# A change to a kernel

A Trainium2 kernel in Tile. Each change is traced through the code before it is run; then its result is given, and at the end why.

## The inputs

From the reference program:

~~~python
D_MODEL = 1024
BATCH = 1
SEQ = 256
DEPTH = 2
CHUNK = 64
N_MIXERS = 2
MIX_WIDTH = D_MODEL // 2
SGU_CHUNK = 128
SGU_HEADS = 4
SGU_HEAD_DIM = MIX_WIDTH // SGU_HEADS
CONV_WIDTH = 3
N_MEM = 256
XA_HEADS = 4
XA_HEAD_DIM = MIX_WIDTH // XA_HEADS
N_EXPERTS = 16
N_GROUPS = 4
GROUP_SIZE = N_EXPERTS // N_GROUPS
TOP_K = 2
D_EXPERT = D_MODEL // 2
N_A = (DEPTH + 1) // 2
N_B = DEPTH // 2
ALPHA = (2 * DEPTH) ** 0.25
BETA = (8 * DEPTH) ** -0.25
LN_EPS = 1e-5
GLA_HEADS = 4
GLA_DK = 64
GLA_DV = 128
GLA_GATE_RANK = 16
GLA_GATE_TEMP = 16.0
GLA_CHUNK = 64
DIFF_HEADS = 4
DIFF_DK = 64
DIFF_DV = 128
N_BUCKETS = 32
MAX_DISTANCE = 128
MLA_HEADS = 16
MLA_Q_LORA = 256
MLA_KV_LORA = 128
MLA_NOPE = 64
MLA_ROPE = 32
MLA_DV = 64
ROPE_THETA = 10000.0
D_FF = 2816
N_EXPERTS_2 = 8
Q_BLOCK = 128
DEEPNORM_ALPHA = (2 * DEPTH) ** 0.25
DEEPNORM_BETA = (8 * DEPTH) ** -0.25
N_EVEN = (DEPTH + 1) // 2
N_ODD = DEPTH // 2
EVEN_IN = sum(EVEN_IN_WIDTHS)
ODD_OUT = MLA_HEADS * MLA_DV
def setup_inputs(seed=0):
    out = dict(first_inputs(seed))
    for name, value in second_inputs(seed + 1).items():
        if name != "x":
            out[name + "_2"] = value
    return out
def setup_inputs(seed=0):
    import zlib
    import numpy as np
    out = dict(_drawn_inputs(seed))
    spreads = {}
    factors = {'sgu_ln_g': 3.819,
     'sgu_b': 3.033,
     'gla_gate_up_2': 2.756,
     'gla_gate_bias_2': 5.897,
     'gla_norm_gain_2': 8.0,
     'diff_norm_gain_2': 8.0,
     'mla_q_norm_gain_2': 8.0,
     'mla_kv_norm_gain_2': 8.0}
    for name, (base, spread) in spreads.items():
        noise = np.random.default_rng([zlib.crc32(name.encode()), seed]).standard_normal(out[name].shape)
        drawn = base * np.exp(spread * noise) if base else spread * noise
        out[name] = jnp.asarray(drawn.astype(out[name].dtype))
    for name, factor in factors.items():
        out[name] = (out[name] * factor).astype(out[name].dtype)
    return out
~~~

## The kernel

This version passes the check below. Parts that the changes do not touch are left out, as marked.

~~~python
from contextlib import ExitStack
import numpy as np
import concourse.bass as bass
import concourse.tile as tile
from concourse import mybir
from concourse._compat import with_exitstack
F32 = mybir.dt.float32
F32R = mybir.dt.float32r
BF = mybir.dt.bfloat16
I32 = mybir.dt.int32
AF = mybir.ActivationFunctionType
OP = mybir.AluOpType
AX = mybir.AxisListType
ET = mybir.EngineType
PSUM = bass.MemoryType.PSUM
DRAM = bass.MemoryType.DRAM
D = 1024
T = 256
ALPHA = 4.0 ** 0.25
E1, F1, CAP1 = 16, 512, 64
E2, F2, CAP2 = 8, 2816, 128
NSL = F2 // 256
N_RAW, N_HL = 12, 6
WARM0, WARM = 30, 24
# ... lines 25 to 31 stand in the diff
    0, 128, 256, 384, 512, 640, 672, 673, 674, 678, 686)
C_N = 687
P_GLA, P_DIFF, P_Q, P_KV, P_CONV, P_LAM, P_N = 0, 1, 2, 4, 5, 17, 21
def half(i, n=128):
    return slice(i * n, i * n + n)
class Stream:
    def __init__(self, k, chunks, ahead=1, limit=None, room=None):
        self.k, self.chunks, self.ahead = k, chunks, ahead
        self.p_raw, self.p_hl, self.small = room or k.p_raw, k.p_hl, room is not None
        self.loaded, self.done, self.pos, self.pool, self.deep = 0, 0, 0, [], 0
        self.raw, self.ready, self.room = [], [], {}
        self.limit = len(chunks) if limit is None else limit
    def load(self, upto, parts=1):
        k = self.k
        while self.loaded < min(upto, len(self.chunks)):
            src, halves, whole = self.chunks[self.loaded]
            if whole == "narrow":
                raw = k.p_c.tile([128, int(1024 * halves)], F32, name="narrow")
            elif whole == "hl":
                raw = self.p_hl.tile([128, int(1024 * halves)], F32, name="whl", tag="whl")
            else:
                raw = self.p_raw.tile([128, int(1024 * halves)], F32, name="raw", tag="raw")
# ... lines 54 to 57 left out
            self.raw.append((raw, halves, whole))
            self.loaded += 1
    def _split(self):
        k, nc = self.k, self.k.nc
        if self.small:
            src, halves, whole = self.chunks[self.done]
        else:
            self.load(self.done + 1)
# ... lines 66 to 72 stand in the diff
                r = self.p_raw.tile([128, 1024], F32, name="raw", tag="raw")
# ... lines 74 to 79 stand in the diff
            hl = room[h] if room else self.p_hl.tile([128, 2, 1024], F32R, name="whl", tag="whl")
            hi, lo = hl[:, 0, :n], hl[:, 1, :n]
            nc.scalar.activation(hi, r, AF.Copy)
# ... lines 83 to 96 stand in the diff
        return out
    def prepare(self, n):
        while self.done < min(self.pos + n, self.limit):
            self._split()
    def allow(self, limit):
        self.limit = limit
class Banks:
    def __init__(self, k, banks, pool=None, tags=None):
        self.k, self.banks, self.pool, self.tags, self.n = k, banks, pool, tags, 0
    def tile(self, shape, dt, name, tag=None):
        if self.pool is not None and tag not in self.tags:
            return self.pool.tile(shape, dt, name=name, tag=tag)
        self.n += 1
        return self.k.p_ps.tile(shape, dt, name=name, tag=f"b{self.banks[self.n % len(self.banks)]}")
class Begin:
    def __init__(self, k, stream, limit=None):
        self.k, self.stream, self.limit = k, stream, limit
    def allow(self):
        if self.limit is not None:
# ... lines 116 to 119 left out
    def more(self):
        self.w.append(self.stream.get(256, ahead=0))
    def mul(self, xt, t, which=(0, 1)):
# ... lines 123 to 137 left out
        self.low, self.all = low, all
# ... lines 139 to 152 left out
    def __init__(self, k, stream, mt, form, dst, limit=None):
# ... lines 154 to 170 left out
class Kern:
    def __init__(self, ctx, tc, a, upto):
        self.ctx, self.tc, self.nc, self.a, self.upto = ctx, tc, tc.nc, a, upto
        nc = self.nc
        def pool(name, bufs, **kw):
            return ctx.enter_context(tc.tile_pool(name=name, bufs=bufs, **kw))
        self.p_c = pool("const", 1)
# ... lines 178 to 180 left out
        self.p_xt = pool("xt", 1)
# ... lines 182 to 192 left out
        self.ident = c[:, C_ID:C_ID + 128]
        self.ones = c[:, C_ONES:C_ONES + 128]
        self.iota = c[:, C_IOTA:C_IOTA + 128]
# ... lines 196 to 199 left out
        src = a["rb"]
# ... lines 201 to 210 left out
        self.nc.vector.tensor_tensor(lo, src, hi, op=OP.subtract)
    def warm(self, n, src=None):
        src = self.bf if src is None else src
        ps = self.p_ps.tile([128, 256], F32, name="warm", tag="b3")
# ... lines 215 to 220 left out
        for i, ((sh, sl), (mh, ml)) in enumerate(pairs):
# ... lines 222 to 231 left out
    def quad(self, out, jobs, start=True, stop=True):
        for i, (x, *w) in enumerate(jobs):
            for c in range(4):
                self.mm(out[half(c, 32)], x, w[c], start and i == 0, stop and i == len(jobs) - 1)
    def slot_out(self, room, ps, gate):
        yh, yl = room
        self.nc.scalar.activation(yh, ps, AF.Copy, scale=gate)
        self.nc.vector.scalar_tensor_tensor(yl, ps, gate, yh, op0=OP.mult, op1=OP.subtract)
        return yh, yl
    def rows(self, x, k, s=slice(None)):
        return x[0][:, k, s], None if x[1] is None else x[1][:, k, s]
    def lin_a(self, w, xt, ps, t, order=None):
        self.mm3(ps, [(self.rows(xt, k, half(t)), w[k]) for k in (order or range(len(w)))])
    def lin_b(self, w, xt, ps, nb=2):
# ... lines 246 to 248 left out
    def new_xt(self):
        xh = self.p_xt.tile([128, 8, 256], F32R, name="xh", tag="xh")
        xl = self.p_xt.tile([128, 8, 256], F32R, name="xl", tag="xl")
        return xh, xl
    def xt_room(self, h):
        return self.p_xt.tile([128, 2, 1024], F32R, name=f"room{h}", tag="xh" if h == 0 else "xl")
    def raw_room(self, h):
        return self.p_raw.tile([128, 2, 1024], F32R, name=f"room{h}", tag="raw")
    def load_act(self, src, xt, stream=None):
        raw = self.p_raw.tile([128, 8, 256], F32, name="xraw", tag="raw")
# ... lines 259 to 268 left out
        src = self.a["lnp"]
# ... lines 270 to 314 left out
        held = {}
# ... lines 316 to 339 left out
    def out_proj(self, stream, cat, x, pp, ln, room, begin, order=None, free=False):
# ... lines 341 to 360 left out
        ms, xt = {}, []
# ... lines 362 to 380 left out
    def ln_banks(self, pre, src, gb, pp, begin=None, add=None):
# ... lines 382 to 415 left out
        xt = self.new_xt()
# ... lines 417 to 423 left out
        nc.vector.tensor_reduce(nm, src, axis=AX.X, op=OP.max, negate=True)
# ... lines 425 to 436 left out
        ps = pp.tile([128, 2, 256], F32, name="sc", tag="at")
# ... lines 438 to 453 left out
        ps = {}
# ... lines 455 to 477 left out
    def proj(self, stream, xt, pp, form, dst, j, func=AF.Copy):
        ps = pp.tile([128, 2, 256], F32, name="zps", tag="mm")
# ... lines 480 to 503 left out
        src = a["sgu_gb"]
# ... lines 505 to 610 left out
    def logits(self, stream, xt, pool, pp, n, tag, between=None):
        ps = pp.tile([128, 256], F32, name="rps", tag="mm")
        self.narrow(stream, [x.bitcast(F32) for x in xt], ps, 4)
# ... lines 614 to 618 left out
        ps = pp.tile([128, 2, n], F32, name="rpt", tag="mm")
# ... lines 620 to 630 left out
        nc.vector.tensor_reduce(m, vals, axis=AX.X, op=OP.max)
# ... lines 632 to 635 left out
        nc.vector.tensor_reduce(k, oh, axis=AX.X, op=OP.max)
# ... lines 637 to 642 left out
        ps = pp.tile([128, 3, n], F32, name="posps", tag="mm")
        st, on = self.bf[:, 0:128], self.bf[:, 128:256]
# ... lines 645 to 649 left out
        pm = pool.tile([128, 2, n], F32, name="pm")
        nc.vector.scalar_tensor_tensor(pm, ps[:, 0:2, :], 1.0, mask, op0=OP.add, op1=OP.mult)
        nc.vector.tensor_scalar(pm, pm, -1.0, None, op0=OP.add)
        cnt = pool.tile([128, n], F32, name="cnt")
        nc.vector.tensor_copy(cnt, ps[:, 2, :])
        return pm, cnt
    def most(self, pool, cnt):
        big = pool.tile([128, 1], F32, name="big")
        self.nc.vector.tensor_reduce(big, cnt, axis=AX.X, op=OP.max)
        bigi = pool.tile([128, 1], I32, name="bigi")
        self.nc.vector.tensor_copy(bigi, big)
        return bigi
    def token_split(self, x):
        h = self.p_xt.tile([128, 2, D], F32R, name="xth", tag="xh")
        lo = self.p_xt.tile([128, 2, D], F32R, name="xtl", tag="xl")
# ... lines 665 to 669 left out
    def slot_rows(self, pool, pp, pm, cb, e, idx, tag="mm", scr="h", bufs=2):
        nc = self.nc
        ps = pp.tile([128, 2, 256], F32, name="slps", tag=tag)
# ... lines 673 to 681 left out
        sT = pool.tile([128, 256], F32R, name="sT", tag="sT", bufs=bufs)
# ... lines 683 to 689 left out
        sh = [128, 2, 4, 4]
# ... lines 691 to 693 left out
        sel = pool.tile(sh, F32, name="sel")
# ... lines 695 to 699 left out
        _, og = self.first_max(pool, m1, C_DESC4, [128, 2, 4], "g")
# ... lines 701 to 703 left out
        cb = pool.tile([128, 2, E1], F32, name="cb")
        nc.vector.tensor_tensor(cb, flat(sc), mask, op=OP.mult)
        s = pool.tile([128, 2], F32, name="gsum")
        nc.vector.tensor_reduce(s, cb, axis=AX.X, op=OP.add)
        nc.vector.reciprocal(s, s)
        nc.vector.tensor_tensor(cb, cb, s[:, :, None].to_broadcast([128, 2, E1]), op=OP.mult)
        pm, cnt = self.positions(pool, pp, mask, E1)
        return cb, pm, cnt
    def turned_hidden(self, h, hh, hl, g, u, pg, tag, after=None):
# ... lines 713 to 718 left out
        ps = pg.tile([128, 2, 256], F32, name="tb", tag=tag)
# ... lines 720 to 723 left out
    def dense1(self, stream, xt, wt, e, halves, acc, pool, pg, py, began=None):
# ... lines 725 to 752 left out
    def moe1(self, layer, stream, x, xt, fill, began, begin):
# ... lines 754 to 756 left out
        with ExitStack() as st:
# ... lines 758 to 776 left out
            acc = st.enter_context(tc.tile_pool(name=f"acc{layer}", bufs=1, space=PSUM))
            ya = [[acc.tile([128, 512], F32, name=f"ya{t}{h}") for h in range(2)] for t in range(2)]
            bank = lambda t, c: ya[t][c]
            with ExitStack() as st2:
# ... lines 781 to 784 left out
                def gather(es):
                    n = 4
                    S = w2.tile([128, 2, 4, CAP1], F32R, name="S", tag="S", bufs=1)
                    for t in range(2):
                        nc.vector.tensor_tensor(S[:, t, :n], self.iota[:, None, :CAP1].to_broadcast([128, n, CAP1]),
                                                pm[:, t, es[0]:es[0] + n, None].to_broadcast([128, n, CAP1]), op=OP.is_equal)
                    xs = w2.tile([128, 8, 4, CAP1], F32, name="xe", tag="xe", bufs=1)
                    for i, e in enumerate(es):
                        xe[e] = xs[:, :, i]
                    for k in range(8):
                        ps = pp.tile([128, 4, CAP1], F32, name="gps", tag="mm")
                        for i, src in enumerate((xth, xtl)):
                            for t in range(2):
                                self.mm(ps[:, :n], src[:, t, half(k)], S[:, t, :n], i == t == 0, i == t == 1)
                        if k % 2:
                            nc.vector.tensor_copy(xs[:, k, :n], ps[:, :n])
                        else:
                            nc.scalar.activation(xs[:, k, :n], ps[:, :n], AF.Copy)
# ... lines 803 to 835 left out
                    ys[e] = self.slot_out([self.p_c.tile([128, 512], F32R, name="sy", tag=t) for t in ("lng", "lnb")], ps, slots[e][1])
                def scatter(e):
                    for t in range(2):
                        for c in range(2):
                            if e == 0:
                                self.mm(ya[t][c], self.ident, pre[:, t, half(c, 512)], True, False)
                        for i in range(2):
                            for c in range(2):
                                r = half(c, 64)
                                self.mm(ya[t][c], slots[e][0][r, half(t)], ys[e][i][r, :], False, e == E1 - 1 and i == 1)
                    del slots[e], ys[e]
# ... lines 847 to 865 left out
    def turned(self, x, pg, tag, whole=False):
        xt = (self.p_xt.tile([128, 8, 256], F32, name="xt", tag="xh"), None) if whole else self.new_xt()
# ... lines 868 to 879 left out
        self.nc.vector.tensor_scalar(w, pm, float(cap), None, op0=OP.is_ge)
        self.nc.vector.tensor_tensor(w, w, cb, op=OP.mult)
        return w
    def rest1(self, layer, bank, x, cb, pm, bigi, part):
        nc, tc = self.nc, self.tc
        rv = nc.values_load(bigi[0:1, 0:1], engines=BRANCH, min_val=0, max_val=T)
        with tc.If(rv > CAP1):
            with ExitStack() as st:
                p1 = st.enter_context(tc.tile_pool(name=f"rest{layer}", bufs=1))
                pg, py = Banks(self, (0, 1)), Banks(self, (2, 3))
                room = st.enter_context(tc.tile_pool(name=f"rr{layer}", bufs=2))
                wt = self.left(p1, pm, cb, CAP1, E1)
# ... lines 892 to 911 left out
        ps = pp.tile([128, 512], F32, name="bps", tag="mm")
        nc.tensor.matmul(ps, rb, self.oh, start=True, stop=True)
# ... lines 914 to 916 left out
    def rms(self, pool, pp, o, b):
        nc = self.nc
        sq = pool.tile([128, 2, 256], F32, name="sq", tag="w", bufs=self.nw)
        sums = pp.tile([128, 2, 2], F32, name="rmss", tag="at")
# ... lines 921 to 930 left out
    def even(self, stream, x, xt, began, begin, pool, pp):
# ... lines 932 to 946 left out
        two = [self.p_raw.tile([128, 2, 1024], F32, name=f"room{i}", tag="raw") for i in range(2)]
# ... lines 948 to 964 left out
        def gates():
            ps, tmp = [], [w(), w()]
            for d in range(2):
                ps.append(pp.tile([128, 2, 256], F32, name="glps", tag="at"))
# ... lines 969 to 1026 left out
        at = {}
        def gla_attn(b):
# ... lines 1029 to 1034 left out
            for h in range(2):
                at[2 * b + h] = pool.tile([128, 2, 2, 128], F32, name="attn", tag="w", bufs=self.nw)
# ... lines 1037 to 1142 left out
    def gate_up(self, stream, xt, pool, pg, began=None):
        nc = self.nc
        if began is not None:
            began.mul(xt, 1)
            self.order(False)
            h = pool.tile([128, 2, 256], F32, name="fh", tag="fh")
            hh = pool.tile([128, 2, 256], F32R, name="fhh", tag="fhh")
            hl = pool.tile([128, 2, 256], F32R, name="fhl", tag="fhl")
            self.turned_hidden(h, hh, hl, *began.ps, pg, "fgu")
            return hh, hl
        g = []
        for i in range(2):
            ps = pg.tile([128, 2, 256], F32, name="fgu", tag="fgu")
# ... lines 1156 to 1158 left out
            g.append(ps)
        h = pool.tile([128, 2, 256], F32, name="fh", tag="fh")
        hh = pool.tile([128, 2, 256], F32R, name="fhh", tag="fhh")
        hl = pool.tile([128, 2, 256], F32R, name="fhl", tag="fhl")
        nc.scalar.activation(h, g[0], AF.Silu)
        nc.vector.tensor_tensor(h, h, g[1], op=OP.mult)
        self.split(hh, hl, h)
        return hh, hl
    def dense_down(self, w, h, ya, start, stop):
        for t in range(2):
            for c in range(2):
# ... lines 1170 to 1178 stand in the diff
            pend = h
        self.dense_down(stream.get(1024), pend, ya, False, True)
    def four(self, pool):
        return [[pool.tile([128, 512], F32, name=f"fy{t}{h}") for h in range(2)] for t in range(2)]
    def ffn(self, stream, x, xt, began, begin, ln):
        nc, tc = self.nc, self.tc
        pre = self.p_x.tile([128, 2, D], F32, name="pre", tag="x")
        with ExitStack() as st:
            pool = st.enter_context(tc.tile_pool(name="ffn", bufs=2))
            py = st.enter_context(tc.tile_pool(name="ffny", bufs=1, space=PSUM))
            ya = self.four(py)
            self.swiglu(stream, xt, pool, Banks(self, (0, 1, 2, 3)), ya, began)
# ... lines 1191 to 1193 left out
            xt = self.ln_banks(pre, part, gb, Banks(self, (0, 1)), begin, lambda t, c: nc.vector.scalar_tensor_tensor(
                part(t, c), x[:, t, half(c, 512)], ALPHA, ya[t][c], op0=OP.mult, op1=OP.add))
        return pre, xt
    def odd(self, stream, x, xt, began, begin, pool, pp):
        nc, a, c = self.nc, self.a, self.c
        qg, kvg = self.par[:, P_Q:P_Q + 2], self.par[:, P_KV:P_KV + 1]
        room = lambda h: pool.tile([128, 2, 1024], F32R, name=f"room{h}")
        hl = pool.tile([128, 2, 3, 256], F32R, name="room0")
        hi, lo = hl[:, 0], hl[:, 1]
# ... lines 1203 to 1210 left out
        def norm(dst, src, n):
            sums = self.p_s.tile([128, 2], F32, name="rmss")
# ... lines 1213 to 1232 left out
        ps = turn(krt)
# ... lines 1234 to 1240 left out
        v = [self.p_c.tile([128, 1024], F32, name=f"ov{t}", tag=t) for t in ("lng", "lnb")]
# ... lines 1242 to 1247 left out
        for t in range(2):
            for q in range(2):
                ps = pp.tile([128, 512], F32, name="zps", tag="mm")
                cols = half(q, 512)
# ... lines 1252 to 1256 left out
        for j in range(4):
            ps = pp.tile([128, 2, 256], F32, name="zps", tag="mm")
            cols = half(j, 256)
# ... lines 1260 to 1275 left out
        def queries(i, w, j):
            ps = pp.tile([128, 2, 256], F32, name="zps", tag="mm")
            cols = half(j, 256)
# ... lines 1279 to 1295 left out
        return self.out_proj(stream, catT, x, pp, 6, room, begin, free=True)
    def route2(self, pool, w2, pp, ps):
        nc = self.nc
        sh = [128, 2, E2]
# ... lines 1300 to 1306 left out
        pm, cnt = self.positions(pool, pp, both, E2)
# ... lines 1308 to 1310 left out
        nc.vector.scalar_tensor_tensor(key, cnt[:, 1:], 8.0, self.c[:, C_DESC8 + 1:C_DESC8 + 8], op0=OP.mult, op1=OP.add)
        gt = w2.tile(sq, F32, name="gt", tag="sel", bufs=1)
        nc.vector.tensor_tensor(gt, key[:, None, :].to_broadcast(sq), key[:, :, None].to_broadcast(sq), op=OP.is_gt)
        rank = pool.tile([128, n], F32, name="rank")
        nc.vector.tensor_reduce(rank, gt, axis=AX.X, op=OP.add)
        perm = pool.tile(sq, F32, name="perm")
        nc.vector.tensor_tensor(perm, rank[:, None, :].to_broadcast(sq), self.iota[:, 0:n, None].to_broadcast(sq), op=OP.is_equal)
        nc.vector.tensor_tensor(gt, perm, self.iota[:, None, 1:E2].to_broadcast(sq), op=OP.mult)
        idx = pool.tile([128, n], F32, name="idx")
        nc.vector.tensor_reduce(idx, gt, axis=AX.X, op=OP.add)
        idxi = pool.tile([128, n], I32, name="idxi")
        nc.vector.tensor_copy(idxi, idx)
        self.ranked = (idxi, {})
        nc.vector.tensor_tensor(m2, m2, m1, op=OP.subtract)
# ... lines 1325 to 1329 left out
        nc.vector.tensor_tensor(ex, ex, w1, op=OP.mult)
        cb = pool.tile(sh, F32, name="cb")
        nc.vector.tensor_tensor(cb, o1, w1.to_broadcast(sh), op=OP.mult)
        nc.vector.tensor_tensor(lg, o2, ex.to_broadcast(sh), op=OP.mult)
        nc.vector.tensor_tensor(cb, cb, lg, op=OP.add)
# ... lines 1335 to 1354 stand in the diff
            regs[r] = self.nc.values_load(idx[0:1, r:r + 1], engines=[ET.SP], min_val=1, max_val=E2 - 1)
        return regs[r]
    def jobs2(self):
        out = [(None, s) for s in range(DENSE2)]
# ... lines 1359 to 1365 stand in the diff
        out, turned, last = [], None, None
        for j in [*jobs, None, None]:
            out += [("up", *j)] if j else []
            out += [("down", *turned)] if turned else []
            turned = None
            if last is not None:
                if isinstance(last[0], int):
                    turned = last
                out.append(("hid" if turned else "down", *last))
            out += [("more", *j)] if j else []
            last = j
        return out
# ... lines 1378 to 1384 stand in the diff
            return (lambda: w[bass.ds(self.index2(r), 1), j].rearrange("o p f -> (o p) f")), 2, r >= HEAVY
        c = []
        for step, r, s in self.steps2(jobs):
            if step == "up":
                c += [chunk(r, 2 * s), chunk(r, 2 * s + 1)]
            elif step == "down":
                c.append(chunk(r, 2 * NSL + s))
        return c
    def moe2(self, stream, x, xt, began, ln, out):
        nc, tc = self.nc, self.tc
        pre = self.p_x.tile([128, 2, D], F32, name="pre", tag="x")
        with ExitStack() as st:
            pool = st.enter_context(tc.tile_pool(name="m2", bufs=1))
            w2 = st.enter_context(tc.tile_pool(name="m2w", bufs=2))
            p0 = st.enter_context(tc.tile_pool(name="m2y0", bufs=1, space=PSUM))
            pg, early = Banks(self, (0, 1)), Banks(self, (0, 1))
            lg = self.logits(stream, xt, w2, early, E2, "fh")
            cb, pm, pms, cbs, cap, over = self.route2(pool, w2, early, lg)
# ... lines 1403 to 1409 stand in the diff
            before, after = dict(zip(SEQ2[1:], SEQ2)), dict(zip(SEQ2, SEQ2[1:]))
            lo, hi = half(0, 64), half(1, 64)
            def up(r, s):
# ... lines 1413 to 1425 stand in the diff
                if r < SMALL:
                    self.pair(ps, [(xe[r][:, k], g[0], u[0]) for k, (g, u) in w])
                else:
                    ps, h = ps[:, 0:128], h[:, 0:128]
                    self.quad(ps, [(xe[r][:, k], *(v[0][:, half(j)] for v in (g, u) for j in range(2))) for k, (g, u) in w])
                nc.scalar.activation(h[hi], ps[lo], AF.Silu)
                nc.vector.tensor_tensor(h[hi], h[hi], ps[hi], op=OP.mult)
# ... lines 1433 to 1445 stand in the diff
                    for j in range(2):
                        nc.tensor.transpose(ps[:, j, :], h[hi, half(j)], self.ident[hi, hi])
                else:
                    nc.tensor.transpose(ps.rearrange("p j n -> p (j n)"), h[hi], self.ident[hi, hi])
                hT = w2.tile([128, 2, n], F32, name="lhT", tag="fhh")
                nc.scalar.activation(hT, ps, AF.Copy)
                return hT
# ... lines 1453 to 1514 stand in the diff
                for k in range(m):
                    for t in range(2):
                        self.mm(ps[:, k], x[:, t, half(m * q + k)], sel[r][:, t], t == 0, t == 1)
                v = xe["small" if r in small else r][:, half(q, m)]
                if r < HEAVY:
                    self.split(v[:, :, 0], v[:, :, 1], ps)
                else:
# ... lines 1522 to 1528 stand in the diff
                self.mm(ps, slots[r][0][rows, half(t)], y[i][rows, :], start, i == 1)
            def scatter(r, t, c):
                ps = pg.tile([128, 512], F32, name="scps", tag="fgu")
                for i in range(2):
                    spread(r, i, t, c, ps, i == 0)
                v = pre[:, t, half(c, 512)]
                nc.vector.tensor_tensor(v, v, ps, op=OP.add)
            def more(r, s):
                b = before.get(r)
                b = "small" if b == small[-1] else None if b in small else b
                if b is not None and 2 <= s < 6:
                    scatter(b, (s - 2) // 2, (s - 2) % 2)
                n = after.get(r)
                if n is not None and n not in small:
                    if s == 5:
# ... lines 1544 to 1551 stand in the diff
                        for c in range(2):
                            self.mm(bank[t][c], self.ident, pre[:, t, half(c, 512)], True, False)
            gb, bank, hidden = [], [], {}
            for step, r, s in self.steps2(self.jobs2()):
                if step == "up":
                    if r == SEQ2[0] and s == 0:
# ... lines 1558 to 1566 stand in the diff
                    hidden[r, s] = up(r, s)
                elif step == "hid":
                    hidden[r, s] = hid(r, s, hidden[r, s])
                elif step == "down":
                    down(r, s, hidden.pop((r, s)))
                else:
                    more(r, s)
            for i in range(2):
                for t in range(2):
                    for c in range(2):
                        spread(last, i, t, c, bank[t][c], False)
            fixed.__exit__(None, None, None)
            self.rest2(pre, bank, x, cb, pm, cap, over, w2)
            self.ln_out(pre, bank, gb, out)
    def rest2(self, pre, bank, x, cb, pm, cap, over, p1):
        nc, tc = self.nc, self.tc
        rv = nc.values_load(over[0:1, 0:1], engines=BRANCH, min_val=0, max_val=T)
# ... lines 1584 to 1597 stand in the diff
                        nc.vector.scalar_tensor_tensor(v, bank[t][c], wt[:, t, e:e + 1], v, op0=OP.mult, op1=OP.add)
            for t in range(2):
                for c in range(2):
                    nc.scalar.activation(bank[t][c], pre[:, t, half(c, 512)], AF.Copy)
    def ln_out(self, pre, bank, gb, out):
# ... lines 1603 to 1607 left out
        for t in range(2):
            for c in range(2):
                nc.vector.bn_stats(st[:, t, c, :], bank[t][c])
            a, b = self.ln_rs(st[:, t])
            steps.append(a)
            ms.append(b)
        piece = lambda t, c: pre[:, t, half(c, 512)]
        def centre():
            nc.vector.tensor_scalar(nm, ms[1][0], -1.0, None, op0=OP.mult)
            for c in range(2):
                v = piece(1, c)
                nc.scalar.activation(v, bank[1][c], AF.Identity, bias=nm)
                nc.gpsimd.tensor_tensor(v, v, gb[0][:, half(c, 512)], op=OP.mult)
        def first(c):
            nc.vector.scalar_tensor_tensor(piece(0, c), bank[0][c], ms[0][0], gb[0][:, half(c, 512)], op0=OP.subtract, op1=OP.mult)
# ... lines 1623 to 1634 left out
    def run(self, out):
# ... lines 1636 to 1639 left out
        def full(n, whole=False):
            pos[0] += n
            return [(wd[i], 2, whole) for i in range(pos[0] - n, pos[0])]
        def small():
# ... lines 1644 to 1669 left out
        stream = Stream(self, chunks, limit=n0)
        starts = [0, 6, 10, 13, 14, 15, 16, n0, n0 + 5, n0 + 8, n0 + 11, n0 + 12, n0 + 13, n0 + 14, n1, n1 + 8, n1 + 13, n1 + 16, n1 + 17, n1 + 18,
                  n1 + 19, n2, n2 + 6, n2 + 9, n2 + 10, n2 + 11, n2 + 12, n2 + 20, len(chunks)]
        stream.pool = [l for l, i, j in zip(POOL, starts, starts[1:]) for _ in range(i, j)]
# ... lines 1674 to 1688 left out
        xt = self.new_xt()
# ... lines 1690 to 1693 left out
        with ExitStack() as st:
# ... lines 1695 to 1699 left out
            mt = tuple(self.p_raw.tile([128, 8, 256], F32R, name=nm, tag="raw") for nm in ("memh", "meml"))
# ... lines 1701 to 1710 left out
            began = BeginWhole(self, stream, n1)
# ... lines 1712 to 1714 left out
            began, begin = began, Begin(self, stream)
# ... lines 1716 to 1718 left out
        began, begin = begin, BeginWhole(self, stream, len(chunks), low=True)
        x, xt = self.moe1(1, stream, x, xt, None, began, begin)
        if stop(x):
            return
        began, begin = begin, Begin(self, stream)
        x, xt = mixer("even", 9, self.even, stream, x, xt, began, begin)
        if stop(x):
            return
        began, begin = begin, BeginWhole(self, stream, all=True)
        x, xt = self.ffn(stream, x, xt, began, begin, 5)
        if stop(x):
            return
        began, begin = begin, Begin(self, stream)
        x, xt = mixer("odd", 6, self.odd, stream, x, xt, began, begin)
# ... lines 1733 to 1750 left out
    same = j // 64 == i // 64
# ... lines 1752 to 1809 left out
    half = []
# ... lines 1811 to 1856 left out
~~~

## The check

Each version is built for the chip and then run in the instruction-level simulator with its race detector on. The run must end, and the outputs must be finite and agree with the reference within bounds. A version can fail by a data race, a semaphore race, a deadlock, NaN or inf, wrong values, a read of memory that it has not written, or a refusal by the build. The simulator fills memory that was never written with NaN and refuses most reads of bytes that still belong to an earlier tile. Tile gives a tile its slot at its first write; tiles of one tag take their slots in the order in which the code first writes them, while other ready work may be reordered; a deadlock over slots is found when the kernel is built. The race detector takes semaphore waits and drains, with what follows from them, as order. Queue order serves between TensorE's matmuls and transposes, except in the row-tile case below; on another engine it does not order a compute instruction's write after an earlier compute instruction's read, whatever the distance. It also counts as data races, when nothing orders them, two engines on one PSUM bank and 32-partition quadrant, reads included; two matmuls from different row tiles of one tiling mode into one bank and quadrant; and two Pool instructions in which different Q7 cores both read or both write the same 16 partitions, the cores being counted from each operand's start partition. A wait on an engine's compute instruction covers its earlier compute instructions. Most reads of SBUF or PSUM bytes last written under another tensor's name are refused, padding included.

## Change 1, to the kernel above

~~~diff
--- before.py
+++ after.py
@@ -25,7 +25,8 @@
 POOL = tuple(map(int, "0021001000012221112220221210"))
 LAG = 2
 DENSE2, HEAVY, SMALL, CAP3 = 3, 3, 4, 32
-SEQ2, AMONG2 = (4, 0, 5, 1, 6, 2, 3), (4, 0, 4, 0, 0, 0, 0)
+FIRST, TAIL = -1, 7
+SEQ2, AMONG2 = (4, 0, 5, 1, 6, 2, 3), (3, 0, 3, 0, 2, 0, 0)
 RSQ = (1024 / 27) ** 2
 BRANCH = [ET.PE, ET.DVE, ET.Activation, ET.SP]
 C_ID, C_FT, C_BT, C_IOTA, C_ONES, C_SUM4, C_CIDX, C_PIDX, C_DESC4, C_DESC8, C_QIDX = (
@@ -66,7 +67,7 @@
             raw, halves, whole = self.raw.pop(0)
         room = self.room.pop(self.done, None)
         self.done += 1
-        out = []
+        out, raws = [], []
         n = min(1024, int(1024 * halves))
         for h in range(max(1, int(halves))):
             if self.small:
@@ -74,6 +75,7 @@
                 nc.sync.dma_start(r, src[:, half(h, 1024)])
             else:
                 r = raw[:, half(h, n)]
+            raws.append(r)
             if whole:
                 out.append((r, None))
                 continue
@@ -83,14 +85,16 @@
             on = nc.gpsimd if h >= 2 - (self.pool[self.done - 1] if self.pool else 0) else nc.vector
             on.tensor_tensor(lo, r, hi, op=OP.subtract)
             out.append((hi, lo))
-        self.ready.append(out)
+        self.ready.append((out, raws))
     def get(self, cols, ahead=None):
         self.pos += 1
         self.prepare(self.ahead if ahead is None else ahead)
         while sum(not c[2] for c in self.chunks[self.pos:self.done]) < self.deep and self.done < min(self.pos + 6, self.limit):
             self._split()
         out = []
-        for hi, lo in self.ready.pop(0):
+        ready, raws = self.ready.pop(0)
+        self.raws = [r[:, half(j, cols)] for r in raws for j in range(r.shape[-1] // cols)]
+        for hi, lo in ready:
             for j in range(hi.shape[-1] // cols):
                 s = half(j, cols)
                 out.append((hi[:, s], lo[:, s] if lo is not None else None))
@@ -1170,9 +1174,9 @@
                 cs = half(c, 512)
                 self.mm3(ya[t][c], [((h[0][:, k, half(t)], h[1][:, k, half(t)]), (w[k][0][:, cs], w[k][1][:, cs])) for k in range(2)],
                          start=start, stop=stop)
-    def swiglu(self, stream, xt, pool, pg, ya, began=None):
+    def swiglu(self, stream, xt, pool, pg, ya, began=None, n=NSL):
         pend = None
-        for s in range(NSL):
+        for s in range(n):
             h = self.gate_up(stream, xt, pool, pg, began if s == 0 else None)
             if pend is not None:
                 self.dense_down(stream.get(1024), pend, ya, s == 1, False)
@@ -1335,20 +1339,24 @@
         out = [cb, pm]
         sh = [128, 2, n, n]
         tmp = w2.tile(sh, F32, name="permt", tag="sT", bufs=1)
-        for name, src in (("pms", pm), ("cbs", cb)):
-            o = pool.tile([128, 2, n], F32, name=name)
+        for name, src, less in (("pms", pm, float(CAP2)), ("cbs", cb, 0.0)):
+            o = pool.tile([128, 2, n + 2], F32, name=name)
             nc.vector.tensor_tensor(tmp, perm[:, None].to_broadcast(sh), src[:, :, None, 1:].to_broadcast(sh), op=OP.mult)
-            nc.vector.tensor_reduce(o, tmp, axis=AX.X, op=OP.add)
+            nc.vector.tensor_reduce(o[:, :, 1:n + 1], tmp, axis=AX.X, op=OP.add)
+            nc.vector.tensor_copy(o[:, :, 0:1], src[:, :, 0:1])
+            nc.vector.tensor_scalar(o[:, :, n + 1:], src[:, :, 0:1], less, None, op0=OP.subtract)
             out.append(o)
-        cap = pool.tile([128, n], F32, name="cap")
+        full = pool.tile([128, E2], F32, name="cap")
+        nc.vector.memset(full[:, 0:1], float(CAP2 + CAP3))
+        cap = full[:, 1:]
         nc.vector.tensor_scalar(cap, rank, float(HEAVY) - 0.5, float(CAP2 - CAP1), op0=OP.is_lt, op1=OP.mult)
         mid = pool.tile([128, n], F32, name="mid")
         nc.vector.tensor_scalar(mid, rank, float(SMALL) - 0.5, float(CAP1 - CAP3), op0=OP.is_lt, op1=OP.mult)
         nc.vector.scalar_tensor_tensor(cap, mid, float(CAP3), cap, op0=OP.add, op1=OP.add)
-        over = pool.tile([128, n], F32, name="over")
-        nc.vector.tensor_tensor(over, cnt[:, 1:], cap, op=OP.subtract)
+        over = pool.tile([128, E2], F32, name="over")
+        nc.vector.tensor_tensor(over, cnt, full, op=OP.subtract)
         nc.vector.tensor_scalar(over, over, 0.0, None, op0=OP.max)
-        return (*out, cap, self.most(pool, over))
+        return (*out, full, self.most(pool, over))
     def index2(self, r):
         idx, regs = self.ranked
         if r not in regs:
@@ -1359,7 +1367,8 @@
         for r, n in zip(SEQ2, AMONG2):
             at = [(2 * i + 1) * NSL // (2 * n) for i in range(n)]
             for s in range(NSL):
-                out += [(None, sum(d is None for d, _ in out))] * at.count(s)
+                for _ in range(at.count(s)):
+                    out.append((FIRST, DENSE2 + sum(d == FIRST for d, _ in out)))
                 out.append((r, s))
         return out
     def steps2(self, jobs):
@@ -1378,7 +1387,7 @@
     def chunks2(self, jobs):
         w = self.a["w_moe2"]
         def chunk(r, j):
-            if r is None:
+            if r is None or r == FIRST:
                 return w[0, j], 2, False
             if callable(r):
                 return w[r(), j], 2, False
@@ -1403,7 +1412,7 @@
             for t in range(2):
                 nc.gpsimd.tensor_scalar(pre[:, t], x[:, t], ALPHA, None, op0=OP.mult)
             y0 = self.four(p0)
-            xe, sel, slots, ys = {}, {}, {}, {}
+            xe, sel, slots, ys, sums = {}, {}, {}, {}, {}
             size = lambda r: CAP2 if r < HEAVY else CAP1 if r < SMALL else CAP3
             small = range(SMALL, E2 - 1)
             last = SEQ2[-1]
@@ -1413,13 +1422,22 @@
                 if r is None:
                     return self.gate_up(stream, xt, w2, pg, began if s == 0 else None)
                 ps = pg.tile([128, 2, 256], F32, name="sgu", tag="fgu")
-                h = w2.tile([128, 2, 256], F32, name="sh", tag="fh")[:, 0]
+                h = w2.tile([128, 2, 256], F32, name="sh", tag="fh")
+                h, t = h[:, 0], h[:, 1, 0:128]
                 if r < HEAVY:
+                    raws = []
                     for i in range(2):
                         w = stream.get(256)
+                        raws.append(stream.raws)
                         self.mm3(ps[:, i, :], [((xe[r][:, k, 0], xe[r][:, k, 1]), w[k]) for k in range(8)])
                     nc.scalar.activation(h, ps[:, 0, :], AF.Silu)
                     nc.vector.tensor_tensor(h, h, ps[:, 1, :], op=OP.mult)
+                    if r == FIRST:
+                        ps = p0.tile([128, 128], F32, name="tgu", tag="fy11")
+                        self.quad(ps, [(xe[TAIL][:, k], *(v[:, half(j)] for v in w for j in range(2))) for k, w in enumerate(zip(*raws))])
+                        nc.scalar.activation(t[hi], ps[lo], AF.Silu)
+                        nc.vector.tensor_tensor(t[hi], t[hi], ps[hi], op=OP.mult)
+                        return h, t
                     return h
                 ps = ps[:, 0]
                 w = enumerate(zip(stream.get(256), stream.get(256)))
@@ -1433,13 +1451,20 @@
                 return h
             def hid(r, s, h):
                 if r < HEAVY:
-                    ps = pg.tile([128, 2, 128], F32, name="shT", tag="fgu")
+                    ps = pg.tile([128, 320], F32, name="shT", tag="fgu")
+                    tail = None
+                    if r == FIRST:
+                        h, t = h
+                        tail = w2.tile([128, 2, CAP3], F32, name="thT", tag="thT")
+                        nc.tensor.transpose(ps[:, 256:], t[hi], self.ident[hi, hi])
+                        nc.scalar.activation(tail.rearrange("p j n -> p (j n)"), ps[:, 256:], AF.Copy)
                     for j in range(2):
-                        nc.tensor.transpose(ps[:, j, :], h[:, half(j)], self.ident)
+                        nc.tensor.transpose(ps[:, half(j)], h[:, half(j)], self.ident)
+                    ps = ps[:, 0:256].rearrange("p (j n) -> p j n", j=2)
                     hh = w2.tile([128, 2, 128], F32R, name="shh", tag="fhh")
                     hl = w2.tile([128, 2, 128], F32R, name="shl", tag="fhl")
                     self.split(hh, hl, ps)
-                    return hh, hl
+                    return hh, hl, tail
                 n = size(r)
                 ps = pg.tile([128, 2, n], F32, name="lT", tag="fgu")
                 if r < SMALL:
@@ -1453,62 +1478,80 @@
             def down(r, s, h):
                 w = stream.get(1024)
                 if r is None:
-                    self.dense_down(w, h, y0, s == 0, s == NSL - 1)
-                    if s == NSL - 1:
+                    self.dense_down(w, h, y0, s == 0, s == DENSE2 - 1)
+                    if s == DENSE2 - 1:
                         for t in range(2):
                             for c in range(2):
                                 v = pre[:, t, half(c, 512)]
                                 nc.vector.scalar_tensor_tensor(v, y0[t][c], cb[:, t, 0:1], v, op0=OP.mult, op1=OP.add)
                     return
-                start, stop = s == 0, s == NSL - 1
-                if start:
+                start, stop = s == (DENSE2 if r == FIRST else 0), s == NSL - 1
+                if start and r == FIRST:
+                    ys[r] = [p0.tile([128, 512], F32, name=f"zy{c}", tag=f"fy0{c}") for c in range(2)]
+                    ys[TAIL] = p0.tile([128, 512], F32, name="ty", tag="fy10")
+                elif start:
                     ys[r] = [self.p_ps.tile([128, 512], F32, name=f"sy{c}", tag=f"b{2 + c}") for c in range(2 if r < HEAVY else 1)]
+                def quarters(y):
+                    self.quad(y, [(x[:, k], *(stream.raws[k][:, half(j, 256)] for j in range(4))) for k in range(2)], start, stop)
+                def collect(q, y):
+                    for j in range(4):
+                        nc.scalar.activation(ys["small"][half(q, 32), half(j, 256)], y[half(j, 32)], AF.Copy)
+                x = h
                 cs = [half(c, 512) for c in range(2)]
                 if r < HEAVY:
                     for c in range(2):
                         self.mm3(ys[r][c], [((h[0][:, k, :], h[1][:, k, :]), (w[k][0][:, cs[c]], w[k][1][:, cs[c]])) for k in range(2)],
                                  start=start, stop=stop)
+                    if r == FIRST:
+                        x = h[2]
+                        quarters(ys[TAIL][:, 0:256])
                 elif r < SMALL:
                     self.pair(ys[r][0], [(h[:, k], w[k][0][:, cs[0]], w[k][0][:, cs[1]]) for k in range(2)], start, stop)
                 else:
-                    self.quad(ys[r][0][:, 0:256], [(h[:, k], *(w[k][0][:, half(j, 256)] for j in range(4))) for k in range(2)], start, stop)
+                    quarters(ys[r][0][:, 0:256])
                 if not stop:
                     return
+                if r == FIRST:
+                    collect(3, ys[TAIL][:, 0:256])
                 if r in small:
                     if r == small[0]:
                         ys["small"] = w2.tile([128, 1024], F32, name="yq", bufs=1)
-                        nc.gpsimd.memset(ys["small"][half(0, 32)], 0.0)
-                    for j in range(4):
-                        nc.scalar.activation(ys["small"][half(r - SMALL + 1, 32), half(j, 256)], ys[r][0][half(j, 32), 0:256], AF.Copy)
+                    collect(r - SMALL, ys[r][0][:, 0:256])
                     if r != small[-1]:
                         return
                     r = "small"
                     src = [ys[r][:, half(c, 512)] for c in range(2)]
                 else:
                     src = ys[r]
-                room = [self.p_c.tile([128, 2, 512], F32R, name="sy", tag=t) for t in ("lng", "lnb")]
+                if r == FIRST:
+                    room = self.p_xt.tile([128, 2, 2, 512], F32R, name="zo", tag="xl")
+                    room = [room[:, 0], room[:, 1]]
+                else:
+                    room = [self.p_c.tile([128, 2, 512], F32R, name="sy", tag=t) for t in ("lng", "lnb")]
                 ys[r] = [self.slot_out([y[:, c] for y in room], v, slots[r][1]) for c, v in enumerate(src)]
             def select(r):
                 n = size(r)
                 if r in small:
-                    m = len(small)
+                    m = len(small) + 1
                     sel[r] = w2.tile([128, 2, m, n], F32, name="sel", tag="sel", bufs=1)
                     for t in range(2):
                         nc.vector.tensor_tensor(sel[r][:, t], self.iota[:, None, :n].to_broadcast([128, m, n]),
-                                                pms[:, t, SMALL:, None].to_broadcast([128, m, n]), op=OP.is_equal)
+                                                pms[:, t, SMALL + 1:, None].to_broadcast([128, m, n]), op=OP.is_equal)
                     sel[r] = sel[r].rearrange("p t m n -> p t (m n)")
-                    t = w2.tile([128, 8, m * n], F32, name="xq", bufs=1)
-                    for e in small:
+                    t = w2.tile([128, 8, m * n], F32, name="xq", tag="xq", bufs=1)
+                    for e in (*small, TAIL):
                         xe[e] = t[:, :, half(e - SMALL, n)]
                     xe["small"] = t
                     return
                 sel[r] = w2.tile([128, 2, n], F32, name="sel", tag="sel", bufs=1)
                 for t in range(2):
-                    nc.vector.tensor_scalar(sel[r][:, t], self.iota[:, :n], pms[:, t, r:r + 1], None, op0=OP.is_equal)
-                if r < HEAVY:
+                    nc.vector.tensor_scalar(sel[r][:, t], self.iota[:, :n], pms[:, t, r + 1:r + 2], None, op0=OP.is_equal)
+                if r == FIRST:
                     xe[r] = w2.tile([128, 8, 2, CAP2], F32R, name="xe", tag="xe", bufs=1)
+                elif r < HEAVY:
+                    xe[r] = self.p_xt.tile([128, 8, 2, CAP2], F32R, name="xe", tag="xh")
                 else:
-                    xe[r] = w2.tile([128, 8, CAP1], F32, name="xl", tag="xl", bufs=1)
+                    xe[r] = w2.tile([128, 8, CAP1], F32, name="xl", tag="xq", bufs=1)
             def gather(r, q):
                 n, m = sel[r].shape[-1], 4 if r < HEAVY or r in small else 8
                 ps = pg.tile([128, m, n], F32, name="gps", tag="fgu")
@@ -1522,7 +1565,7 @@
                     nc.scalar.activation(v, ps, AF.Copy)
             def rows(r):
                 idx = C_PIDX if r == "small" or r < HEAVY else C_CIDX
-                e, idx = (slice(SMALL - 1, E2 - 1), C_QIDX) if r == "small" else (r, idx)
+                e, idx = (slice(SMALL + 1, TAIL + 2), C_QIDX) if r == "small" else (r + 1, idx)
                 slots[r] = self.slot_rows(w2, pg, pms, cbs, e, self.c[:, idx:idx + 1], "fgu", "fh", 1)
             def spread(r, i, t, c, ps, start):
                 rows, y = (slice(0, 128), ys[r][c]) if r == "small" or r < HEAVY else (half(c, 64), ys[r][0])
@@ -1544,8 +1587,19 @@
                         select(n)
                     if s in (7, 8) and (n < HEAVY or s == 7):
                         gather(n, s - 7)
-                if s == 6 and r is not None and r not in small[:-1]:
+                if r is None and s > 0:
+                    r = (FIRST, small[0])[s - 1]
+                    select(r)
+                    for q in range(2):
+                        gather(r, q)
+                    return
+                if s == 6 and r not in (None, FIRST, *small[:-1]):
                     rows("small" if r in small else r)
+                if (r, s) == (small[-1], 3):
+                    rows(FIRST)
+                if (r, s) in ((small[-1], NSL - 1), (after[small[-1]], 0)):
+                    for c in range(2):
+                        scatter(FIRST, s == 0, c)
                 if r == last and s == 8:
                     bank.extend(self.four(p0))
                     for t in range(2):
@@ -1558,9 +1612,6 @@
                         fixed = tc.manual_schedule(engines={ET.PE, ET.DVE, ET.Activation})
                         fixed.__enter__()
                         stream.deep = 2
-                        select(r)
-                        for q in range(2):
-                            gather(r, q)
                     if r == last and s == 2:
                         v = w2.tile([128, 2, D], F32, name="lngb", tag="xe", bufs=1)
                         gb = self.load_ln(ln, (v[:, 0], v[:, 1]), nc.scalar)
@@ -1584,14 +1635,15 @@
         with tc.If(rv > 0):
             wt = p1.tile([128, 2, E2], F32, name="left", bufs=1)
             for t in range(2):
-                nc.vector.tensor_tensor(wt[:, t, 1:], pm[:, t, 1:], cap, op=OP.is_ge)
-                nc.vector.tensor_tensor(wt[:, t, 1:], wt[:, t, 1:], cb[:, t, 1:], op=OP.mult)
+                nc.vector.tensor_tensor(wt[:, t], pm[:, t], cap, op=OP.is_ge)
+                nc.vector.tensor_tensor(wt[:, t], wt[:, t], cb[:, t], op=OP.mult)
                 for c in range(2):
                     nc.scalar.activation(pre[:, t, half(c, 512)], bank[t][c], AF.Copy)
             pg = Banks(self, (0, 1, 2, 3))
             xt = self.turned(x, pg, "fgu")
-            for e in range(1, E2):
-                self.swiglu(Stream(self, self.chunks2([(lambda e=e: e, s) for s in range(NSL)])), xt, p1, pg, bank)
+            for e in range(E2):
+                todo = range(0 if e else DENSE2, NSL)
+                self.swiglu(Stream(self, self.chunks2([(lambda e=e: e, s) for s in todo])), xt, p1, pg, bank, n=len(todo))
                 for t in range(2):
                     for c in range(2):
                         v = pre[:, t, half(c, 512)]
~~~

### Trace

1. Hunks in order.
 - Constants: `FIRST, TAIL = -1, 7`; `AMONG2` becomes (3,0,3,0,2,0,0).
 - `Stream`: `ready` now carries raw views; `get` sets `self.raws`, so the raw tiles (tag `raw`) that FIRST's tail reads live longer.
 - `swiglu`: gains `n`.
 - `route2`: `pms`, `cbs` grow to 9 columns; `cap`, `over` to 8.
 - `jobs2`/`chunks2`: expert 0's slices 3 to 10 become FIRST jobs.
 - `up`: for FIRST, adds a PSUM tile under `fy11` and a tail in `h[:,1]`.
 - `hid`: `ps` becomes [128,320]; adds `thT`.
 - `down`: FIRST accumulates in `fy00`, `fy01`, `fy10`; its room takes tag `xl`.
 - `select`: FIRST takes `xe`; heavy ranks move to `xh`; rank 3 shares `xq`.
 - `rows`: the index of a single rank shifts by one; the small slice becomes `slice(SMALL + 1, TAIL + 2)`.
 - `more`: `rows(FIRST)` at (6,3); `scatter(FIRST)` at (6,10) and (2,0).
 - `rest2`: covers expert 0.

2. Do the jobs cover eleven slices? For n=3, `at` is 11//6, 33//6, 55//6 = 1, 5, 9; for n=2 it is 2, 8. That gives 3+3+2 = 8 FIRST jobs, numbered 3 to 10. With the three None jobs this makes 11. `isinstance(last[0], int)` holds for -1, so FIRST gets a `hid` step and None does not.

3. Do the columns agree? Column 0 is expert 0, columns 1 to 7 are ranks 0 to 6, and column 8 is expert 0 minus 128. FIRST reads `r + 1:r + 2` = 0:1. The small selection reads `SMALL + 1:` = columns 5 to 8, four blocks of 32, and `half(e - SMALL, n)` puts TAIL in block 3. `collect(3, ...)` and `slice(SMALL + 1, TAIL + 2)` agree with that order. Unselected tokens hold -1, hence -129 in column 8, and match no slot. `full[:, 0:1]` is memset and `full[:, 1:]` is written before `over` reads it.

4. Do the raw operands fit? A two-half chunk gives two raws of 1024, so eight views of 256 for `get(256)` and two of 1024 for `get(1024)`. `zip(*raws)` gives eight pairs, and `quad` gets four 128-wide operands. At the second `get`, splits run at most to `pos + 6`, so the two held raws plus those ahead stay under `N_RAW` = 12 if that is the pool's depth, whose line is left out. No cycle is visible there.

5. The FIRST tail in PSUM. `y0` is last read in `down(None, 2)`, which runs after `up(4,0)`. `up(FIRST,3)` writes `fy11` afterwards, and `down(FIRST,3)` writes `fy00`, `fy01`, `fy10`. These are four separate banks. The final FIRST `down` comes during expert 6, before `self.four(p0)` at (3,8), so those slots are free by then.

6. In `hid`, is there a conflict between row tiles? `t[hi]` sits on partitions 64 to 127 and writes `ps[:, 256:]`; the full transposes then write `ps[:, half(j)]` in the same bank. The ACT copy of columns 256 to 319 stands between. It waits for the first transpose, and since one bank's accesses by two engines within a tensor are serialized, the later transposes wait for the copy. The order is therefore carried through ACT.

7. Slots `xh`, `xl`, `xe`, `xq`. The last read of `xt` that the printed lines show is in `up(None,2)`; rank 0's `xe` is written from expert 4's slice 5 onward. The heavy tile is 8·2·128·4 = 8 KiB, equal to an `xh` tile, and `zo` is 2·2·512·4 = 8 KiB in `xl`. `lngb` takes `xe` at (3,2), after FIRST's last `up` beside (6,8). Rank 3's `xl` takes `xq` during rank 2, after rank 6's last `up`. `ys["small"]` is created when rank 4 ends, before `collect(3, ...)`, and all four blocks of it are written before `slot_out`.

8. Slot `sT`. `rows` calls `self.slot_rows(w2, pg, pms, cbs, e, ..., "fgu", "fh", 1)`, and the callee allocates `sT = pool.tile([128, 256], F32R, name="sT", tag="sT", bufs=bufs)` with `bufs` = 1. `spread` reads `slots[r][0][rows, half(t)]`, 256 token columns, which is the shape of `sT`. So one slot matrix can be live at a time. Does the new timing keep to that?

9. Run it by hand. `before[6]` is 1. `rows(1)` runs at (1,6). Rank 1's scatters come from `if b is not None and 2 <= s < 6`, at (6,2), (6,3), (6,4) and (6,5). Before the change the next `rows` came at (6,6), so the single slot was free. Now `(r, s) == (small[-1], 3)` calls `rows(FIRST)` at (6,3), while `scatter(1,1,0)` and `scatter(1,1,1)` at (6,4) and (6,5) have still to read rank 1's `sT`.

10. A second overlap follows. `rows("small")` runs at (6,6), while FIRST's `sT` is read by `scatter(FIRST, ...)` at (6,10) and (2,0). Once more, two `sT` tiles would have to be live in one slot.

11. Can the machine order its way out? `tc.manual_schedule(engines={ET.PE, ET.DVE, ET.Activation})` is entered at `up(4,0)` and left only after the last spread, so these three engines follow code order. If FIRST's `sT` is written on DVE or ACT, that write waits for the PE scatter at (6,5). Before that scatter, PE must do `hid(6,3)` at (6,4), which transposes the `h` of `up(6,3)`, and `hid(6,4)` at (6,5). `hid(6,4)` needs the Silu on ACT and the multiply on DVE issued in `up(6,4)`.

12. If the blocked write sits on either engine, that engine's part of `up(6,4)` stands behind it. Then PE waits for `h`, `h` waits for the blocked engine, and that engine waits for PE. The cycle is closed, and a cycle over slots is found at build.

13. One point is hidden: the lines of `slot_rows` that write `sT` and return it are left out. Pool cannot read `slps` in PSUM, so a direct comparison falls to DVE. A Pool write from the scratch tile would escape the fixed order and could weaken the cycle.

14. `rest2`. For e=0, `todo` is 3 to 10 and `n` is 8, so eleven slices are not run over again. `wt[:, t]`, `pm[:, t]`, `cap` and `cb[:, t]` are all [128, 8]. Expert 0's overflow past 160 slots is taken there for slices 3 to 10, while slices 0 to 2 were already done for every token. This place closes.

15. Weighing. The arithmetic, banks and shapes agree, and the row-tile question is closed by the ACT copy. The one fault is the single `sT` slot asked to hold rank 1's and FIRST's matrices from (6,3), and then FIRST's and small's from (6,6), under a fixed engine order. It is met at build as a deadlock, before any simulated value. The forecast is D, with doubt only over the engine that writes `sT`.

Verdict before the run: it deadlocks (chance of passing: 21 in 100).

### Result

The version deadlocked.

~~~text
DeadlockException: Deadlock detected!
Tile sT_20552 (needed by I-20553, InstTensorScalarPtr from kernel.py::687) is waiting for a slot of tag 'sT' (without tag= or offset=, a tile's tag is its name) of pool 'm2w' (bufs=1); all of that tag's slots are held by sT_19761.
Tile lT_20607 (needed by I-20608, InstMatmult from kernel.py::1474) is waiting for a slot of tag 'b1' of pool 'banks' (bufs=1); all of that tag's slots are held by slps_20547.
Tile raw_20822 (needed by I-20823, InstDMACopy from kernel.py::58) is waiting for a slot of tag 'raw' (without tag= or offset=, a tile's tag is its name) of pool 'raw' (bufs=12); all of that tag's slots are held by raw_20479, raw_20481, raw_20517, raw_20559, raw_20561, raw_20597, raw_20617, raw_20619, raw_20655, raw_20679, raw_20687, raw_20820.
If the tiles on a line above must be live at the same time, raise bufs= for their tag or give some of them another tag.
  line 1905, in kernel: with tile.TileContext(nc) as tc:
~~~

## Trying a fix

Steps 9 and 10 found it. The first line's held sT_19761 is rank 1's matrix and its waiting sT_20552 FIRST's; its DVE write closes step 12's cycle. lT_20607 on 'b1' and raw_20822 on 'raw' queue behind. With one `sT` slot, both overlaps need distinct lifetimes; reordering supplies them without space.

~~~diff
--- before.py
+++ after.py
@@ -1595,10 +1595,10 @@
                     return
                 if s == 6 and r not in (None, FIRST, *small[:-1]):
-                    rows("small" if r in small else r)
-                if (r, s) == (small[-1], 3):
-                    rows(FIRST)
+                    rows(FIRST if r in small else r)
                 if (r, s) in ((small[-1], NSL - 1), (after[small[-1]], 0)):
                     for c in range(2):
                         scatter(FIRST, s == 0, c)
+                if (r, s) == (after[small[-1]], 0):
+                    rows("small")
                 if r == last and s == 8:
                     bank.extend(self.four(p0))
~~~

Rank 1's last scatter is at (6,5), FIRST's rows at (6,6), its gate is read at (6,9), and its scatters end at (2,0). Small's rows follow there, before its gate is needed at (2,1) and its scatters at (2,2) to (2,5); rank 2's rows stay at (2,6). One sT slot then suffices, with no added space. The risk is a hidden second fault in 'raw' lifetimes or values; the ordering itself looks sound. Chance of passing: 77 in 100.

The patched version passed the check.

The run confirms that one `sT` slot suffices in this order; nothing ran on a chip. The patch cures the fault. It gives up early rows: FIRST's move to (6,6), small's to (2,0), one step before the gate is read. A second `sT` slot is untested.

"queue behind" is false of lT_20607: its wait for `b1` is an edge of the cycle. "DVE write" and "rank 1's" are inferred, partly from left-out lines.

## Why change 1 failed

The rule comes from message and code: under a fixed engine order, a `bufs=1` tag deadlocks when the old tile's last reader cannot run until something placed after the new tile's first write on that write's engine, or held by it, is done. Before the change, the next `rows` came at (6,6), after rank 1's last scatter.

The ring likely closes through a PSUM bank. The slot-row tile of `rows(FIRST)` keeps b1 while the `sT` write waits. `up(6,4)` takes b0, so the transpose of `hid(6,3)` needs b1, and it stands on PE before the scatters at (6,4) and (6,5) that would free the slot.

On a chip. The build stops while the instructions are being ordered, so no program exists and nothing reaches a chip.

The trace in hindsight. Step 9 decided it, with step 11's fixed order.

Step 4's "the two held raws plus those ahead stay under `N_RAW` = 12" counts in code order, and the message does not refute it. Six of the twelve held `raw` tiles are numbered after the blocked lT_20607, so the loads had likely run ahead of the stopped engines. The patched version passes with the same twelve slots.

Step 7 is slightly off in "rank 0's `xe` is written from expert 4's slice 5 onward": `select` only creates the tile at (4,5), and `gather` first writes it at (4,7). Its conclusion stands.

Step 12's edge, "PE waits for `h`", is not the one reported: PE waits earlier, for bank b1 held by slps_20547.

Step 13 rested on left-out lines. The result settles its doubt: I-20553, a TensorScalarPtr, needs the slot and does not escape the order; its engine is not printed.

Step 10's second overlap, FIRST's matrix against small's at (6,6), was not reached; the patched version removes it by making small's rows at (2,0), after FIRST's last scatters.

To carry over. When a change inserts another allocation of a tag into a fixed engine order, list the last reader of the tile whose slot it takes. If that reader comes after the new first write in the code, check whether the reader, or an instruction before it on its engine, needs a result or a slot, such as a PSUM bank, that the waiting write holds up. If it does (for an instruction before the reader: where the order of the reader's engine is fixed too), or if the reader follows the write on the write's own engine, the order deadlocks; if not, the write only waits.
